# A change to a kernel

A Trainium2 kernel in Tile for eight cores. Each change is traced through the code before it is run; then its result is given, and at the end why.

## The inputs

From the reference program:

~~~python
D_MODEL = 1024
BATCH = 1
SEQ = 1024
DEPTH = 1
CHUNK = 64
Q_BLOCK = 128
ATT_WIDTH = D_MODEL // 2
N_DIFF_HEADS = 4
DIFF_HEAD_DIM = ATT_WIDTH // (2 * N_DIFF_HEADS)
GMLP_WIDTH = D_MODEL - ATT_WIDTH
N_GMLP_GROUPS = 4
GMLP_GROUP_DIM = GMLP_WIDTH // N_GMLP_GROUPS
GMLP_CHUNK = 128
IN_WIDTH = 3 * ATT_WIDTH + 2 * GMLP_WIDTH
D_FF = 2816
CONV_WIDTH = 3
ROPE_THETA = 10000.0
LN_EPS = 1e-5
DEEPNORM_ALPHA = (2 * DEPTH) ** 0.25
DEEPNORM_BETA = (8 * DEPTH) ** -0.25
kernel_name = "hybrid_diffattn_gmlp_convffn_deepnorm"
_first_inputs = setup_float32
_narrow_inputs = setup_float32
~~~

The reference program's inputs, by name, type and shape, before any split over the cores:

~~~text
x: bfloat16 [1, 1024, 1024]
w_in: bfloat16 [1, 1024, 2560]
lambda_q1: bfloat16 [1, 64]
lambda_k1: bfloat16 [1, 64]
lambda_q2: bfloat16 [1, 64]
lambda_k2: bfloat16 [1, 64]
subln_g: bfloat16 [1, 128]
gmlp_ln_g: bfloat16 [1, 512]
gmlp_ln_b: bfloat16 [1, 512]
w_spatial: bfloat16 [1, 4, 128, 128]
b_spatial: bfloat16 [1, 4, 128]
w_out: bfloat16 [1, 1024, 1024]
ln1_g: bfloat16 [1, 1024]
ln1_b: bfloat16 [1, 1024]
w_gate: bfloat16 [1, 1024, 2816]
w_up: bfloat16 [1, 1024, 2816]
conv_w: bfloat16 [1, 3, 2816]
conv_b: bfloat16 [1, 2816]
w_down: bfloat16 [1, 2816, 1024]
ln2_g: bfloat16 [1, 1024]
ln2_b: bfloat16 [1, 1024]
~~~

## The kernel

This version passes the check below.

~~~python
import math
import numpy as np
import ml_dtypes
import concourse.bass as bass
from concourse import mybir
F32 = mybir.dt.float32
BF = mybir.dt.bfloat16
ACT = mybir.ActivationFunctionType
ALU = mybir.AluOpType
AX = mybir.AxisListType
ALPHA = 2.0 ** 0.25
LAMBDA_INIT = 0.8 - 0.6 * math.exp(-0.3 * 0)
EPS = 1e-5
ALL8 = ("core_a", "core_b", "hbm")
GROUPS = [list(range(8))]
NEG = -1e30
def input_shard_spec():
    return {
        "x": (None, ALL8, None),
        "w_gate": (None, None, ALL8),
        "w_up": (None, None, ALL8),
        "conv_w": (None, None, ALL8),
        "conv_b": (None, ALL8),
    }
def _bf(a):
    return np.ascontiguousarray(np.asarray(a, dtype=np.float32).astype(ml_dtypes.bfloat16))
def _tables():
    pos = np.arange(1024, dtype=np.float64)
    inv = 1.0 / (10000.0 ** (np.arange(0, 64, 2, dtype=np.float64) / 64))
    ang = pos[None, :] * inv[:, None]
    cos = np.cos(ang)
    sin = np.sin(ang)
    trig = np.stack([cos, sin], axis=1)
    ident = np.eye(128)
    rot = np.zeros((64, 64))
    for j in range(32):
        rot[j + 32, j] = -1.0
        rot[j, j + 32] = 1.0
    sc = np.ones((1, 128))
    sc[0, :64] = 0.125
    big_r = np.zeros((128, 128))
    big_r[:64, :64] = rot
    big_r[64:, 64:] = rot
    tri = np.triu(np.ones((128, 128)))
    mats = np.stack([ident * sc, big_r * sc, tri], axis=1)
    return _bf(trig), _bf(ident), _bf(mats)
def kernel(tc, ins, outs):
    nc = tc.nc
    out = outs[0]
    trig_np, id_np, mats_np = _tables()
    trig_d = nc.inline_tensor(trig_np, name="trig_const")
    id_d = nc.inline_tensor(id_np, name="id_const")
    mats_d = nc.inline_tensor(mats_np, name="mats_const")
    E = mybir.EngineType
    x = ins["x"][0]
    w_in = ins["w_in"][0]
    pid = nc.sync.partition_id()
    head = pid // 2
    def after(later, earlier, sync=True):
        tc.add_manual_dep(later.ins, earlier.ins.name, mybir.DependencyInfo(
            mybir.DependencyClass.Sync if sync else mybir.DependencyClass.NoSync, mybir.DependencyReason.DATA), reason="order")
    with tc.sbuf_pool(name="sb", bufs=1) as pool, tc.sbuf_pool(name="wk", bufs=2) as work, \
            tc.psum_pool(name="pa", bufs=2) as pa, tc.psum_pool(name="pb", bufs=4) as pb, \
            tc.manual_schedule(engines={E.PE, E.Activation, E.DVE, E.SP, E.Pool}):
        def bank(name, dt=F32, shape=None):
            return pb.tile(shape or [128, 512], dt, name=name, tag="B")
        def wide(name):
            return pa.tile([128, 1024], F32, name=name, tag="A")
        NP, KP = 4, 2
        ident = pool.tile([128, 128], BF, name="ident")
        nc.scalar.dma_start(out=ident[:], in_=id_d[:, :])
        mats = pool.tile([128, 3, 128], BF, name="mats")
        nc.scalar.dma_start(out=mats[:], in_=mats_d[:, :, :])
        nc.scalar.preload_act_table_set("gelu_and_others")
        x_own = pool.tile([128, 1024], BF, name="x_own")
        nc.sync.dma_start(out=x_own[:], in_=x[:, :])
        w_qk = pool.tile([128, 8, 128], BF, name="w_qk")
        w_v = pool.tile([128, 8, 128], BF, name="w_v")
        trig = pool.tile([128, 2, 1024], BF, name="trig")
        nc.sync.dma_start(out=w_qk[:, :, 0:64], in_=w_in[:, bass.ds(pid * 64, 64)].rearrange("(k p) c -> p k c", p=128))
        nc.sync.dma_start(out=w_qk[:, :, 64:128], in_=w_in[:, bass.ds(pid * 64 + 512, 64)].rearrange("(k p) c -> p k c", p=128))
        nc.sync.dma_start(out=trig[0:32], in_=trig_d[:, :, :])
        w_zb = pool.tile([128, 8, 1024], BF, name="w_zb", tag="w_zb")
        w_sp = pool.tile([128, 4, 128], BF, name="w_sp")
        bs_bc = pool.tile([128, 512], BF, name="bs_bc")
        gated = []
        def load_zb(h):
            return nc.sync.dma_start(out=w_zb[:, :, h * 512:h * 512 + 512],
                                     in_=w_in[:, 1536 + h * 512:2048 + h * 512].rearrange("(k p) c -> p k c", p=128))
        gated.append(load_zb(1))
        nc.sync.dma_start(out=w_v[:], in_=w_in[:, bass.ds(head * 128 + 1024, 128)].rearrange("(k p) c -> p k c", p=128))
        nc.sync.dma_start(out=w_sp[:], in_=ins["w_spatial"][0].rearrange("g t s -> t g s"))
        nc.sync.dma_start(out=bs_bc[:], in_=ins["b_spatial"].rearrange("o g t -> o (g t)").broadcast_to([128, 512]))
        load_zb(0)
        w_o = pool.tile([128, 8, 1024], BF, name="w_o")
        for h in (1, 0):
            nc.sync.dma_start(out=w_o[:, 4 * h:4 * h + 4, :],
                              in_=ins["w_out"][0, 512 * h:512 * h + 512, :].rearrange("(k p) c -> p k c", p=128))
        w_g = pool.tile([128, 8, 352], BF, name="w_g")
        w_u = pool.tile([128, 8, 352], BF, name="w_u")
        zero = pool.tile([128, 512], BF, name="zero")
        nc.vector.memset(zero[:], 0.0)
        neghalf = pool.tile([128, 4], F32, name="neghalf")
        nc.vector.memset(neghalf[:], -0.5)
        vec = pool.tile([37, 128], BF, name="vec")
        nc.vector.memset(vec[:], 0.0)
        negm = pool.tile([128, 8, 128], BF, name="negm")
        nc.vector.memset(negm[:], 0.0)
        v_aug = pool.tile([128, 8, 129], BF, name="v_aug")
        nc.vector.memset(v_aug[:, :, 128:129], 1.0)
        eps = pool.tile([128, 1], F32, name="eps")
        nc.vector.memset(eps[:], EPS)
        ones = pool.tile([128, 128], BF, name="ones")
        nc.vector.memset(ones[:], 1.0)
        qk_aug = pool.tile([128, 2, 1024], BF, name="qk_aug")
        nc.gpsimd.memset(qk_aug[64:97, :, :], 0.0)
        nc.gpsimd.memset(qk_aug[64:65, 1, :], 1.0)
        qv = qk_aug[96:97, 0, :].rearrange("p (b c) -> p b c", c=128)
        kv = qk_aug[96:97, 1, :].rearrange("p (b c) -> p b c", c=128)
        o_send = pool.tile([128, 8, 128], BF, name="o_send")
        o_recv = pool.tile([128, 8, 128], BF, name="o_recv")
        x1T_send = pool.tile([128, 8, 128], BF, name="x1T_send")
        KORD = (0, 1, 4, 5, 2, 3, 6, 7)
        h_send = [pool.tile([128, 1024], BF, name=f"h_send{i}") for i in range(3)]
        h_recv = [pool.tile([128, 8, 128], BF, name=f"h_recv{i}") for i in range(3)]
        y_send = pool.tile([128, 1024], BF, name="y_send")
        nc.gpsimd.memset(h_send[2][96:128, :], 0.0)
        xT = pool.tile([128, NP, 8, KP, 128], BF, name="xT", tag="xT")
        xoT = pool.tile([128, 8, 128], BF, name="xoT")
        lamv = pool.tile([128, 4, 64], BF, name="lamv")
        ax = pool.tile([128, 1024], BF, name="ax")
        CB = 25
        pT = pool.tile([128, 8, 1024], BF, name="pT", tag="pT")
        with tc.collective(replica_groups=GROUPS, sems=NP + 1, shared_outs=[xT[:], o_recv[:]]) as cc:
            def warm(n):
                wm = wide("warm")
                for i in range(n):
                    nc.tensor.matmul(wm[:, 0:512], zero[:, 0:128], zero[:], start=True, stop=True)
            warm(4)
            for i in range(NP):
                tp = bank("tp", BF, [128, KP, 128])
                for n in range(KP):
                    k = i * KP + n
                    nc.tensor.transpose(tp[:, n, :], x_own[:, k * 128:k * 128 + 128], ident[:])
                dst = xoT[:, i * KP:i * KP + KP, :]
                if i % 2 == 0:
                    nc.vector.tensor_copy(dst, tp[:])
                else:
                    nc.scalar.copy(dst, tp[:])
                inc = cc.remote_dma_broadcast_einops(xT[:, i], dst, remote_sem=cc.sems[i], repeat="R p k f -> S p R k f")
                cc.wait_inc(cc.sems[i], inc, acquire=[xT[:, i]])
            warm(5)
            nc.vector.tensor_copy(trig[32:64], trig[0:32])
            nc.vector.tensor_copy(trig[64:128], trig[0:64])
            nc.gpsimd.memset(qv[:, :, 0:64], NEG)
            nc.gpsimd.memset(kv[:, :, 64:128], 1.0)
            for i, n in enumerate(["lambda_q1", "lambda_k1", "lambda_q2", "lambda_k2"]):
                nc.gpsimd.dma_start(out=lamv[:, i, :], in_=ins[n][0:1, :].broadcast_to([128, 64]))
            nc.gpsimd.dma_start(out=vec[17:21, :], in_=ins["gmlp_ln_g"][0].rearrange("(k p) -> k p", p=128))
            nc.gpsimd.dma_start(out=vec[21:25, :], in_=ins["gmlp_ln_b"][0].rearrange("(k p) -> k p", p=128))
            nc.gpsimd.dma_start(out=vec[16:17, :], in_=ins["subln_g"][0:1, :])
            nc.gpsimd.dma_start(out=vec[0:8, :], in_=ins["ln1_g"][0].rearrange("(k p) -> k p", p=128))
            nc.gpsimd.dma_start(out=vec[8:16, :], in_=ins["ln1_b"][0].rearrange("(k p) -> k p", p=128))
            for ft, n in ((0, 128), (1, 128), (2, 96)):
                nc.gpsimd.dma_start(out=vec[CB + 3 * ft:CB + 3 + 3 * ft, 0:n], in_=ins["conv_w"][0, :, ft * 128:ft * 128 + n])
            nc.gpsimd.dma_start(out=vec[CB + 9:CB + 11, :], in_=ins["conv_b"][0, 0:256].rearrange("(t f) -> t f", f=128))
            nc.gpsimd.dma_start(out=vec[CB + 11:CB + 12, 0:96], in_=ins["conv_b"][0:1, 256:352])
            nc.gpsimd.tensor_scalar(ax[:], x_own[:], ALPHA, None, ALU.mult)
            def turn(h, qk_ps):
                cs = slice(h * 512, h * 512 + 512)
                qk_sb = work.tile([128, 512], BF, name="qk_sb")
                nc.scalar.copy(qk_sb[:], qk_ps[:])
                qa = work.tile([128, 512], BF, name="qa")
                qb = work.tile([128, 512], BF, name="qb")
                nc.vector.tensor_tensor(qa[:], qk_sb[:], trig[:, 0, cs], ALU.mult)
                nc.vector.tensor_tensor(qb[:], qk_sb[:], trig[:, 1, cs], ALU.mult)
                return qa, qb
            def rope(h, ab):
                cs = slice(h * 512, h * 512 + 512)
                rp = [bank("rq"), bank("rk")]
                for t in range(2):
                    for n in range(2):
                        nc.tensor.matmul(rp[t][0:64, :], mats[:, n, 64 * t:64 * t + 64], ab[n][:], start=(n == 0), stop=(n == 1))
                nc.scalar.copy(qk_aug[0:64, 0, cs], rp[0][0:64, :])
                nc.vector.tensor_copy(qk_aug[0:64, 1, cs], rp[1][0:64, :])
            def v_proj(h, v_ps, b0, b1):
                for b in range(b0, b1):
                    rb = h * 4 + b
                    for k in range(8):
                        nc.tensor.matmul(v_ps[:, b, :], xT[:, k // KP, rb, k % KP, :], w_v[:, k, :],
                                         start=(k == 0), stop=(k == 7))
            def v_copy(h, v_ps):
                nc.vector.tensor_copy(v_aug[:, h * 4:h * 4 + 4, 0:128], v_ps[:])
            def scores(i, s_ps, o):
                qs = slice(i * 128, i * 128 + 128)
                for c0 in range(0, i * 128, 512):
                    c1 = min(c0 + 512, i * 128)
                    nc.tensor.matmul(s_ps[:, o + c0:o + c1], qk_aug[0:65, 0, qs], qk_aug[0:65, 1, c0:c1], start=True, stop=True)
                nc.tensor.matmul(s_ps[:, o + i * 128:o + i * 128 + 128], qk_aug[0:97, 0, qs], qk_aug[0:97, 1, qs], start=True, stop=True)
                nc.vector.tensor_reduce(negm[:, i, 64:65], s_ps[:, o:o + i * 128 + 128], AX.X, ALU.max, negate=True)
            def put_max(i0, i1):
                m_ps = bank("m_ps")
                for i in range(i0, i1):
                    nc.tensor.matmul(m_ps[:, (i - i0) * 128:(i - i0) * 128 + 128], negm[:, i, :], ident[:], start=True, stop=True)
                nc.scalar.copy(qk_aug[64:65, 0, i0 * 128:i1 * 128], m_ps[64:65, 0:(i1 - i0) * 128])
            def probs(js, i0, i1):
                w = (i1 - i0) * 128
                st = bank("st_ps")
                for n, j in enumerate(js):
                    o = n * w
                    ks = slice(j * 128, j * 128 + 128)
                    if j >= i0:
                        d = o + (j - i0) * 128
                        nc.tensor.matmul(st[:, d:d + 128], qk_aug[0:97, 1, ks], qk_aug[0:97, 0, ks], start=True, stop=True)
                        if j + 1 < i1:
                            nc.tensor.matmul(st[:, d + 128:o + w], qk_aug[0:65, 1, ks], qk_aug[0:65, 0, (j + 1) * 128:i1 * 128],
                                             start=True, stop=True)
                    else:
                        nc.tensor.matmul(st[:, o:o + w], qk_aug[0:65, 1, ks], qk_aug[0:65, 0, i0 * 128:i1 * 128], start=True, stop=True)
                if len(js) > 1 and js[-1] <= i0:
                    nc.scalar.activation(pT[:, js[0]:js[-1] + 1, i0 * 128:i1 * 128],
                                         st[:, 0:len(js) * w].rearrange("p (j q) -> p j q", q=w), ACT.Exp)
                else:
                    for n, j in enumerate(js):
                        o = max(j - i0, 0) * 128
                        nc.scalar.activation(pT[:, j, i0 * 128 + o:i1 * 128], st[:, n * w + o:n * w + w], ACT.Exp)
            rec = pool.tile([128, 8], F32, name="rec")
            def attend(i0):
                o_ps = wide("o_ps")[:, 0:512].rearrange("p (n c) -> p n c", n=2)
                for n in range(2):
                    i = i0 + n
                    for j in range(i + 1):
                        nc.tensor.matmul(o_ps[:, n, 0:129], pT[:, j, i * 128:i * 128 + 128], v_aug[:, j, :],
                                         start=(j == 0), stop=(j == i))
                nc.vector.reciprocal(rec[:, i0:i0 + 2], o_ps[:, :, 128])
                nc.vector.tensor_tensor(o_send[:, i0:i0 + 2, :], o_ps[:, :, 0:128],
                                        rec[:, i0:i0 + 2].unsqueeze(2).broadcast_to([128, 2, 128]), ALU.mult)
            lp = pool.tile([128, 2, 64], F32, name="lp")
            ls = pool.tile([128, 2], F32, name="ls")
            le = pool.tile([128, 2], F32, name="le")
            nlam = pool.tile([128, 1], F32, name="nlam")
            qk_ps = [bank("qk0"), bank("qk1")]
            for p in range(NP):
                for h in range(2):
                    for n in range(KP):
                        k = p * KP + n
                        m = nc.tensor.matmul(qk_ps[h][:], w_qk[:, k, :], xT[:, p, 4 * h:4 * h + 4, n, :], start=(k == 0), stop=(k == 7))
                        if p == 0 and h == 0 and n == 0:
                            after(gated[0], m)
                if p < NP - 1:
                    warm(2)
            ab0 = turn(0, qk_ps[0])
            ab1 = turn(1, qk_ps[1])
            rope(0, ab0)
            rope(1, ab1)
            s2, s3, s0, s1 = wide("s_w"), wide("s_w"), bank("s0"), bank("s1")
            scores(2, s2, 0)
            scores(3, s3, 0)
            scores(0, s0, 0)
            scores(1, s1, 0)
            vg = pool.tile([128, 512], F32, name="vg")
            g_ps = bank("g_ps")
            def g_mm(k0, k1):
                for k in range(k0, k1):
                    nc.tensor.matmul(g_ps[:], xoT[:, k, :], w_zb[:, k, 512:1024], start=(k == 0), stop=(k == 7))
            g_mm(0, 4)
            scores(4, wide("s_w"), 0)
            scores(5, wide("s_w"), 0)
            put_max(0, 4)
            g_mm(4, 8)
            nc.scalar.activation(vg[:], g_ps[:], ACT.Gelu)
            nc.scalar.preload_act_table_set("natural_log_exp_and_others")
            scores(6, wide("s_w"), 0)
            v0 = bank("v0", F32, [128, 4, 128])
            v_proj(0, v0, 0, 2)
            scores(7, wide("s_w"), 0)
            put_max(4, 6)
            v_proj(0, v0, 2, 4)
            v_copy(0, v0)
            put_max(6, 8)
            for j in range(4):
                probs([j], 0, 4)
            for js in ([0, 1], [2, 3], [4, 5]):
                probs(js, 4, 6)
            attend(0)
            attend(2)
            wsT = pool.tile([128, 4, 128], BF, name="wsT")
            tpw = bank("tpw", BF, [128, 4, 128])
            for g in range(4):
                nc.tensor.transpose(tpw[:, g, :], w_sp[:, g, :], ident[:])
            nc.vector.tensor_tensor(wsT[:], tpw[:], mats[:, 2, :].unsqueeze(1).broadcast_to([128, 4, 128]), ALU.mult)
            st = pool.tile([128, 4, 6], F32, name="st")
            mv = pool.tile([128, 4, 2], F32, name="mv")
            rs = pool.tile([128, 4], F32, name="rs")
            for g in range(4):
                nc.vector.bn_stats(st[:, g, :], vg[:, g * 128:g * 128 + 128])
            for g in range(4):
                nc.vector.bn_aggr(mv[:, g, :], st[:, g, :])
            nc.gpsimd.tensor_scalar(rs[:], mv[:, :, 1], EPS, None, ALU.add)
            nc.gpsimd.tensor_tensor(rs[:], rs[:], neghalf[:], ALU.pow)
            v1 = wide("v1")[:, 0:512].rearrange("p (b c) -> p b c", b=4)
            v_proj(1, v1, 0, 4)
            v_copy(1, v1)
            for js in ([0, 1], [2, 3], [4, 5], [6, 7]):
                probs(js, 6, 8)
            nc.vector.tensor_tensor(lp[:], lamv[:, 0::2, :], lamv[:, 1::2, :], ALU.mult)
            nc.vector.tensor_reduce(ls[:], lp[:], AX.X, ALU.add)
            nc.scalar.activation(le[:], ls[:], ACT.Exp)
            nc.scalar.preload_act_table_set("gelu_and_others")
            attend(4)
            vec_ps = bank("vec_ps", BF, [128, 64])
            nc.tensor.transpose(vec_ps[:, 0:37], vec[:], ident[0:37, 0:37])
            rw_ps = bank("rw_ps", F32, [128, 4, 128])
            nc.tensor.matmul(rw_ps[:], ones[:], wsT[:], start=True, stop=True)
            vn = pool.tile([128, 4, 128], BF, name="vn")
            for g in range(4):
                nc.vector.tensor_scalar(vn[:, g, :], vg[:, g * 128:g * 128 + 128], mv[:, g, 0:1], rs[:, g:g + 1],
                                        ALU.subtract, ALU.mult)
            cols = pool.tile([128, 37], F32, name="cols")
            nc.vector.tensor_copy(cols[:], vec_ps[:, 0:37])
            attend(6)
            nc.vector.tensor_tensor(nlam[:], le[:, 1:2], le[:, 0:1], ALU.subtract)
            nc.vector.tensor_scalar(nlam[:], nlam[:], -LAMBDA_INIT, None, ALU.add)
            sub_g = pool.tile([128, 1], F32, name="sub_g")
            nc.vector.tensor_scalar(sub_g[:], cols[:, 16:17], 1.0 - LAMBDA_INIT, None, ALU.mult)
            bm = pool.tile([128, 4, 128], F32, name="bm")
            for g in range(4):
                nc.vector.scalar_tensor_tensor(bm[:, g, :], rw_ps[:, g, :], cols[:, 21 + g:22 + g],
                                               bs_bc[:, g * 128:g * 128 + 128], ALU.mult, ALU.add)
            gate_ps = wide("gate_ps")
            for g in range(4):
                nc.tensor.matmul(gate_ps[:, g * 128:g * 128 + 128], vn[:, g, :], wsT[:, g, :], start=True, stop=True)
            inc = cc.remote_dma_broadcast_einops(o_recv[:], o_send[:], remote_sem=cc.sems[NP], rearrange="R p S f -> S p R f")
            o_trig = cc.last_trigger
            cc.wait_inc(cc.sems[NP], inc, acquire=[o_recv[:]])
        d = nc.sync.dma_start(out=w_g[:], in_=ins["w_gate"][0].rearrange("(k p) c -> p k c", p=128))
        after(d, o_trig)
        nc.sync.dma_start(out=w_u[:], in_=ins["w_up"][0].rearrange("(k p) c -> p k c", p=128))
        bc = {}
        for n in ("ln1_g", "ln1_b", "ln2_g", "ln2_b"):
            bc[n] = pool.tile([128, 1024], BF, name=n + "_bc")
            nc.sync.dma_start(out=bc[n][:], in_=ins[n][0:1, :].broadcast_to([128, 1024]))
        x1T = pool.tile([128, NP, 8, KP, 128], BF, name="x1T", tag="xT")
        w_d2 = pool.tile([96, 8, 1024], BF, name="w_d2", tag="pT")
        w_d = pool.tile([128, 8, 2, 1024], BF, name="w_d")
        wd_src = ins["w_down"][0].rearrange("(r f) d -> r f d", r=8)
        with tc.collective(replica_groups=GROUPS, sems=NP + 3, shared_outs=[x1T[:], *[t[:] for t in h_recv]]) as cc:
            sems = list(cc.sems)
            uT_ps = bank("uT_ps", F32, [128, 4, 128])
            for g in range(4):
                for k in range(8):
                    nc.tensor.matmul(uT_ps[:, g, :], w_zb[:, k, g * 128:g * 128 + 128], xoT[:, k, :], start=(k == 0), stop=(k == 7))
            uT = pool.tile([128, 512], BF, name="uT")
            nc.scalar.activation(uT[:].rearrange("p (g t) -> p g t", g=4), uT_ps[:], ACT.Gelu)
            nc.scalar.preload_act_table_set("natural_log_exp_and_others")
            gt = pool.tile([128, 4, 128], BF, name="gt")
            catT = pool.tile([128, 8, 128], BF, name="catT")
            for g in range(4):
                nc.vector.scalar_tensor_tensor(gt[:, g, :], gate_ps[:, g * 128:g * 128 + 128], cols[:, 17 + g:18 + g], bm[:, g, :],
                                               ALU.mult, ALU.add)
            mixs = [bank("mix0"), bank("mix1")]
            for h in range(2):
                nc.tensor.matmul(mixs[h][:], ident[:], ax[:, h * 512:h * 512 + 512], start=True, stop=False)
            def mix_mm(h, k, last=False):
                nc.tensor.matmul(mixs[h][:], catT[:, k, :], w_o[:, k, h * 512:h * 512 + 512], start=False, stop=last)
            od = pool.tile([128, 4, 128], F32, name="od")
            sq = pool.tile([128, 4, 128], BF, name="sq")
            ss = pool.tile([128, 4], F32, name="ss")
            for e in range(2):
                nc.vector.scalar_tensor_tensor(od[:, 2 * e:2 * e + 2, :], o_recv[:, 4 * e + 1:4 * e + 4:2, :], nlam[:],
                                               o_recv[:, 4 * e:4 * e + 3:2, :], ALU.mult, ALU.add)
            for g in range(4):
                nc.vector.scalar_tensor_tensor(sq[:, g, :], od[:, g, :], 1.0, od[:, g, :], ALU.mult, ALU.mult, accum_out=ss[:, g:g + 1])
            nc.scalar.activation(ss[:], ss[:], ACT.Ln, bias=eps[:], scale=1.0 / 128)
            nc.scalar.activation(ss[:], ss[:], ACT.Exp, scale=-0.5)
            nc.vector.tensor_tensor(catT[:, 4:8, :], gt[:], uT[:].rearrange("p (g t) -> p g t", g=4), ALU.mult)
            for h in range(2):
                for k in (4, 5, 6, 7):
                    mix_mm(h, k)
            odn = pool.tile([128, 4, 128], BF, name="odn")
            for g in range(4):
                if g % 2 == 0:
                    nc.vector.tensor_scalar(odn[:, g, :], od[:, g, :], ss[:, g:g + 1], None, ALU.mult)
                else:
                    nc.scalar.activation(odn[:, g, :], od[:, g, :], ACT.Copy, scale=ss[:, g:g + 1])
            tpa = [bank("tpa0", BF, [128, 2, 128]), bank("tpa1", BF, [128, 2, 128])]
            for g in (0, 2, 1, 3):
                nc.tensor.transpose(tpa[g // 2][:, g % 2, :], odn[:, g, :], ident[:])
            nc.vector.tensor_scalar(catT[:, 0:2, :], tpa[0][:], sub_g[:], None, ALU.mult)
            nc.scalar.activation(catT[:, 2:4, :], tpa[1][:], ACT.Copy, scale=sub_g[:])
            for h in range(2):
                for k in range(4):
                    mix_mm(h, k, k == 3)
            warm(6)
            def stats(acc, name):
                s6 = pool.tile([128, 2, 6], F32, name=name + "_s6")
                m2 = pool.tile([128, 2], F32, name=name + "_m2")
                for h in range(2):
                    nc.vector.bn_stats(s6[:, h, :], acc[h][:])
                nc.vector.bn_aggr(m2[:], s6[:])
                rst = pool.tile([128, 1], F32, name=name + "_rst")
                nc.scalar.activation(rst[:], m2[:, 1:2], ACT.Ln, bias=eps[:])
                nc.scalar.activation(rst[:], rst[:], ACT.Exp, scale=-0.5)
                return m2, rst
            m1, rst1 = stats(mixs, "l1")
            nb = pool.tile([128, 1], F32, name="nb")
            nc.vector.scalar_tensor_tensor(nb[:], m1[:, 0:1], -1.0, rst1[:], ALU.mult, ALU.mult)
            xn = pool.tile([128, 1024], BF, name="xn")
            for e in range(2):
                es = slice(e * 256, e * 256 + 256)
                fs = slice(512 + e * 256, 768 + e * 256)
                nc.vector.tensor_scalar(xn[:, es], mixs[0][:, es], m1[:, 0:1], rst1[:], ALU.subtract, ALU.mult)
                nc.scalar.activation(xn[:, fs], mixs[1][:, es], ACT.Identity, bias=nb[:], scale=rst1[:])
            tpx = []
            for i in range(NP):
                tpx.append(bank("tpx", BF, [128, KP, 128]))
                for n in range(KP):
                    k = KORD[i * KP + n]
                    nc.tensor.transpose(tpx[i][:, n, :], xn[:, k * 128:k * 128 + 128], ident[:])
            warm(8)
            for i in range(NP):
                for n in range(KP):
                    q = i * KP + n
                    k = KORD[q]
                    if i % 2 == 0:
                        nc.vector.tensor_scalar(x1T_send[:, q, :], tpx[i][:, n, :], cols[:, k:k + 1], cols[:, 8 + k:9 + k], ALU.mult, ALU.add)
                    else:
                        nc.scalar.activation(x1T_send[:, q, :], tpx[i][:, n, :], ACT.Identity, bias=cols[:, 8 + k:9 + k], scale=cols[:, k:k + 1])
            nc.scalar.preload_act_table_set("silu_and_others")
            for i in range(NP):
                inc = cc.remote_dma_broadcast_einops(x1T[:, i], x1T_send[:, i * KP:i * KP + KP, :], remote_sem=sems[i],
                                                     repeat="R p k f -> S p R k f")
                cc.wait_inc(sems[i], inc, acquire=[x1T[:, i]])
            x_trig = cc.last_trigger
            for r in range(8):
                d = nc.sync.dma_start(out=w_d[:, r, :, :], in_=wd_src[r, 0:256, :].rearrange("(t p) d -> p t d", p=128))
                if r == 0:
                    after(d, x_trig)
            nc.sync.dma_start(out=w_d2[:], in_=wd_src[:, 256:352, :].rearrange("r p d -> p r d"))
            t1 = pool.tile([128, 1024], F32, name="t1", tag="t1")
            ax1 = pool.tile([128, 1024], BF, name="ax1")
            nc.vector.tensor_tensor(t1[:], xn[:], bc["ln1_g"][:], ALU.mult)
            nc.vector.tensor_tensor(t1[:], t1[:], bc["ln1_b"][:], ALU.add)
            nc.vector.tensor_scalar(ax1[:], t1[:], ALPHA, None, ALU.mult)
            def rhs_of(q, h):
                return x1T[:, q // KP, 4 * h:4 * h + 4, q % KP, :]
            for ft, n in ((0, 128), (1, 128), (2, 96)):
                fs = slice(ft * 128, ft * 128 + n)
                gp = wide("gp")
                ups = [bank("up0"), bank("up1")]
                def mm(w, dst, q, h):
                    nc.tensor.matmul(dst, w[:, KORD[q], fs], rhs_of(q, h), start=(q == 0), stop=(q == 7))
                if ft == 0:
                    for p in range(NP):
                        for h in range(2):
                            for q in range(p * KP, p * KP + KP):
                                mm(w_g, gp[0:n, h * 512:h * 512 + 512], q, h)
                        for h in range(2):
                            for q in range(p * KP, p * KP + KP):
                                mm(w_u, ups[h][0:n, :], q, h)
                else:
                    for h in range(2):
                        for q in range(8):
                            mm(w_g, gp[0:n, h * 512:h * 512 + 512], q, h)
                    for h in range(2):
                        for q in range(8):
                            mm(w_u, ups[h][0:n, :], q, h)
                cb = CB + 3 * ft
                yc = work.tile([128, 1024], F32, name="yc")
                nc.scalar.activation(yc[0:n, :], gp[0:n, :], ACT.Identity, bias=cols[0:n, CB + 9 + ft:CB + 10 + ft], scale=cols[0:n, cb + 2:cb + 3])
                nc.vector.scalar_tensor_tensor(yc[0:n, 1:1024], gp[0:n, 0:1023], cols[0:n, cb + 1:cb + 2], yc[0:n, 1:1024], ALU.mult, ALU.add)
                nc.vector.scalar_tensor_tensor(yc[0:n, 2:1024], gp[0:n, 0:1022], cols[0:n, cb:cb + 1], yc[0:n, 2:1024], ALU.mult, ALU.add)
                sg = work.tile([128, 1024], BF, name="sg")
                nc.scalar.activation(sg[0:n, :], yc[0:n, :], ACT.Silu)
                for h in range(2):
                    hs = slice(h * 512, h * 512 + 512)
                    nc.vector.tensor_tensor(h_send[ft][0:n, hs], ups[h][0:n, :], sg[0:n, hs], ALU.mult)
                inc = cc.remote_dma_broadcast_einops(h_recv[ft][:], h_send[ft][:].rearrange("p (s f) -> p s f", s=8),
                                                     remote_sem=sems[NP + ft], rearrange="R p S f -> S p R f")
                cc.wait_inc(sems[NP + ft], inc, acquire=[h_recv[ft][:]])
            nc.scalar.preload_act_table_set("natural_log_exp_and_others")
            dn = [bank("dn0"), bank("dn1")]
            for h in range(2):
                nc.tensor.matmul(dn[h][:], ident[:], ax1[:, h * 512:h * 512 + 512], start=True, stop=False)
            for ft, n in ((0, 128), (1, 128), (2, 96)):
                for h in range(2):
                    hs = slice(h * 512, h * 512 + 512)
                    for r in range(8):
                        wsl = w_d[:, r, ft, hs] if ft < 2 else w_d2[:, r, hs]
                        nc.tensor.matmul(dn[h][:], h_recv[ft][0:n, r, :], wsl, start=False, stop=(ft == 2 and r == 7))
            m2, rst2 = stats(dn, "l2")
            yn = pool.tile([128, 1024], F32, name="yn", tag="t1")
            for h in range(2):
                hs = slice(h * 512, h * 512 + 512)
                nc.vector.scalar_tensor_tensor(yn[:, hs], dn[h][:], m2[:, 0:1], bc["ln2_g"][:, hs], ALU.subtract, ALU.mult)
                nc.vector.scalar_tensor_tensor(y_send[:, hs], yn[:, hs], rst2[:], bc["ln2_b"][:, hs], ALU.mult, ALU.add)
        y_all = pool.tile([128, 8, 1024], BF, name="y_all", tag="w_zb")
        with tc.collective(replica_groups=GROUPS, sems=1, shared_outs=[y_all[:]]) as cc:
            ys = cc.sems[0]
            inc = cc.remote_dma_broadcast_einops(y_all[:], y_send[:], remote_sem=ys, repeat="R p f -> S p R f")
            cc.wait_inc(ys, inc, acquire=[y_all[:]])
            nc.sync.dma_start(out=out[0].rearrange("(r p) d -> p r d", p=128), in_=y_all[:])
~~~

## The check

Each version is built for the chip and then run in the instruction-level simulator with its race detector on. The run must end, and the outputs must be finite and agree with the reference within bounds. A version can fail by a data race, a semaphore race, a deadlock, NaN or inf, wrong values, a read of memory that it has not written, or a refusal by the build. The simulator fills memory that was never written with NaN and refuses most reads of bytes that still belong to an earlier tile. Tile gives a tile its slot at its first write; tiles of one tag take their slots in the order in which the code first writes them, while other ready work may be reordered; a deadlock over slots is found when the kernel is built.

## Change 1, to the kernel above

~~~diff
--- before.py
+++ after.py
@@ -3,6 +3,7 @@
 import ml_dtypes
 import concourse.bass as bass
 from concourse import mybir
+from concourse.replica_groups import get_cc_xor_peer_info
 F32 = mybir.dt.float32
 BF = mybir.dt.bfloat16
 ACT = mybir.ActivationFunctionType
@@ -80,12 +81,12 @@
         nc.sync.dma_start(out=w_qk[:, :, 0:64], in_=w_in[:, bass.ds(pid * 64, 64)].rearrange("(k p) c -> p k c", p=128))
         nc.sync.dma_start(out=w_qk[:, :, 64:128], in_=w_in[:, bass.ds(pid * 64 + 512, 64)].rearrange("(k p) c -> p k c", p=128))
         nc.sync.dma_start(out=trig[0:32], in_=trig_d[:, :, :])
-        w_zb = pool.tile([128, 8, 1024], BF, name="w_zb", tag="w_zb")
+        w_zb = [pool.tile([128, 8, 512], BF, name=f"w_zb{h}", tag=f"w_zb{h}") for h in range(2)]
         w_sp = pool.tile([128, 4, 128], BF, name="w_sp")
         bs_bc = pool.tile([128, 512], BF, name="bs_bc")
         gated = []
         def load_zb(h):
-            return nc.sync.dma_start(out=w_zb[:, :, h * 512:h * 512 + 512],
+            return nc.sync.dma_start(out=w_zb[h][:],
                                      in_=w_in[:, 1536 + h * 512:2048 + h * 512].rearrange("(k p) c -> p k c", p=128))
         gated.append(load_zb(1))
         nc.sync.dma_start(out=w_v[:], in_=w_in[:, bass.ds(head * 128 + 1024, 128)].rearrange("(k p) c -> p k c", p=128))
@@ -262,7 +263,7 @@
             g_ps = bank("g_ps")
             def g_mm(k0, k1):
                 for k in range(k0, k1):
-                    nc.tensor.matmul(g_ps[:], xoT[:, k, :], w_zb[:, k, 512:1024], start=(k == 0), stop=(k == 7))
+                    nc.tensor.matmul(g_ps[:], xoT[:, k, :], w_zb[1][:, k, :], start=(k == 0), stop=(k == 7))
             g_mm(0, 4)
             scores(4, wide("s_w"), 0)
             scores(5, wide("s_w"), 0)
@@ -349,7 +350,7 @@
             uT_ps = bank("uT_ps", F32, [128, 4, 128])
             for g in range(4):
                 for k in range(8):
-                    nc.tensor.matmul(uT_ps[:, g, :], w_zb[:, k, g * 128:g * 128 + 128], xoT[:, k, :], start=(k == 0), stop=(k == 7))
+                    nc.tensor.matmul(uT_ps[:, g, :], w_zb[0][:, k, g * 128:g * 128 + 128], xoT[:, k, :], start=(k == 0), stop=(k == 7))
             uT = pool.tile([128, 512], BF, name="uT")
             nc.scalar.activation(uT[:].rearrange("p (g t) -> p g t", g=4), uT_ps[:], ACT.Gelu)
             nc.scalar.preload_act_table_set("natural_log_exp_and_others")
@@ -489,14 +490,26 @@
                         wsl = w_d[:, r, ft, hs] if ft < 2 else w_d2[:, r, hs]
                         nc.tensor.matmul(dn[h][:], h_recv[ft][0:n, r, :], wsl, start=False, stop=(ft == 2 and r == 7))
             m2, rst2 = stats(dn, "l2")
-            yn = pool.tile([128, 1024], F32, name="yn", tag="t1")
+            nb2 = pool.tile([128, 1], F32, name="nb2")
+            yn = pool.tile([128, 512], F32, name="yn", tag="t1")
+            yb = pool.tile([128, 512], BF, name="yb")
+            nc.vector.scalar_tensor_tensor(yn[:], dn[0][:], m2[:, 0:1], bc["ln2_g"][:, 0:512], ALU.subtract, ALU.mult)
+            nc.vector.scalar_tensor_tensor(nb2[:], m2[:, 0:1], -1.0, rst2[:], ALU.mult, ALU.mult)
+            nc.scalar.activation(yb[:], dn[1][:], ACT.Identity, bias=nb2[:], scale=rst2[:])
+            nc.vector.scalar_tensor_tensor(y_send[:, 0:512], yn[:], rst2[:], bc["ln2_b"][:, 0:512], ALU.mult, ALU.add)
+            nc.vector.tensor_tensor(yb[:], yb[:], bc["ln2_g"][:, 512:1024], ALU.mult)
+            nc.vector.tensor_tensor(y_send[:, 512:1024], yb[:], bc["ln2_b"][:, 512:1024], ALU.add)
+        y_all = [pool.tile([128, 8, 512], BF, name=f"y_all{h}", tag=f"w_zb{h}") for h in range(2)]
+        with tc.collective(replica_groups=GROUPS, sems=2, shared_outs=[y_all[0][:], y_all[1][:]]) as cc:
+            for arm in tc.SwitchCoreId([E.Pool], n=128):
+                rank = arm.logical % 8
+                to = get_cc_xor_peer_info(arm.logical, rank)
+                for h in range(2):
+                    cc.remote_dma(y_all[h][:, rank, :], y_send[:, h * 512:h * 512 + 512], remote_sem=cc.sems[h],
+                                  pid=to.peer_pid, routing_id=to.peer_routing_id, dma_engine_mask=to.peer_dma_mask)
+                if rank == 0:
+                    got = sum(bin(get_cc_xor_peer_info(arm.logical + r, r).peer_dma_mask).count("1") for r in range(8))
+                    for h in range(2):
+                        cc.wait_inc(cc.sems[h], got, acquire=[y_all[h][:]])
             for h in range(2):
-                hs = slice(h * 512, h * 512 + 512)
-                nc.vector.scalar_tensor_tensor(yn[:, hs], dn[h][:], m2[:, 0:1], bc["ln2_g"][:, hs], ALU.subtract, ALU.mult)
-                nc.vector.scalar_tensor_tensor(y_send[:, hs], yn[:, hs], rst2[:], bc["ln2_b"][:, hs], ALU.mult, ALU.add)
-        y_all = pool.tile([128, 8, 1024], BF, name="y_all", tag="w_zb")
-        with tc.collective(replica_groups=GROUPS, sems=1, shared_outs=[y_all[:]]) as cc:
-            ys = cc.sems[0]
-            inc = cc.remote_dma_broadcast_einops(y_all[:], y_send[:], remote_sem=ys, repeat="R p f -> S p R f")
-            cc.wait_inc(ys, inc, acquire=[y_all[:]])
-            nc.sync.dma_start(out=out[0].rearrange("(r p) d -> p r d", p=128), in_=y_all[:])
+                nc.sync.dma_start(out=out[0, :, h * 512:h * 512 + 512].rearrange("(r p) d -> p r d", p=128), in_=y_all[h][:])
~~~

### Trace

**Step 1. The hunks.**
- Import: adds `get_cc_xor_peer_info`.
- `w_zb`: one [128, 8, 1024] tile becomes two [128, 8, 512] tiles, tags `w_zb0` and `w_zb1`; `load_zb(h)` fills `w_zb[h]`.
- `g_mm`: reads `w_zb[1][:, k, :]`.
- `uT_ps` loop: reads `w_zb[0][:, k, g*128:...]`.
- Tail: `yn` shrinks to 512 columns; `nb2` and `yb` are new; half 1 of the last norm goes through ScalarE. `y_all` becomes two tiles on tags `w_zb0`/`w_zb1`. The broadcast becomes `remote_dma` inside `tc.SwitchCoreId([E.Pool], n=128)` with two semaphores, and the store becomes two DMAs.

**Step 2. Do the split weights hold the same columns?** `load_zb(1)` loads columns 1536+512=2048 to 2560, formerly placed at 512:1024, which is what `g_mm` read. `load_zb(0)` loads 1536:2048. In the `uT_ps` loop, g=0 reads 0:128, g=2 reads 256:384 and g=3 reads 384:512, all inside 512. Both loads are traced before their reads, and `after(gated[0], m)` still holds the handle of `load_zb(1)`. The values are unchanged.

**Step 3. Space.** The new bytes per partition are `yb` 1024 and `nb2` 32 after padding. The `t1` slot keeps 4096, since its largest tile is `t1`. The two `w_zb` slots are 8192 each, 16384 as before.

The total is close enough to add up, at 32-byte padding:
- `ident` to `w_u`: 57344.
- `zero` to `qk_aug`: 9824, giving 67168.
- Send and receive buffers through `y_send`: 20480, giving 87648.
- `xT`, `xoT`, `lamv`, `ax`, `pT`: 37376, giving 125024.
- `rec` to `bm`: 7136, giving 132160.
- The four `bc` tiles and `w_d`: 40960, giving 173120.
- `uT` to `odn`: 8224, giving 181344.
- Both stats sets, `nb`, `xn`, `t1`, `ax1`: 8480, giving 189824.
- `nb2` and `yb`: 1056, giving 190880.
- The work pool: 6144 + 8192 + 4096 = 18432, giving 209312.

The Trainium skill's SBUF page gives about 208 KiB usable. The sum leaves about 3,500.

**Step 4. The final norm.** With mean m and reciprocal deviation r, `nb2` is -m·r. `activation(yb, dn[1], Identity, bias=nb2, scale=rst2)` gives dn·r - m·r. The last two VectorE lines multiply by `ln2_g` and add `ln2_b` over 512:1024. Half 0 is the old pair of instructions at h=0. The algebra agrees.

Does the extra rounding matter? `yb` is bf16 before and after the gain: two roundings of relative size about 2^-9, beside an output already rounded to bf16. That is small.

**Step 5. Engines and PSUM.** VectorE reads `dn[0]` for `yn`, and ScalarE reads `dn[1]` for `yb`. Each is a [128, 512] F32 tile, a whole 2 KiB bank, so the two reads meet no common bank. Each instruction has one PSUM tensor. `nb2` is written by VectorE before ScalarE reads it, and `yb` passes ScalarE to VectorE; both are tracked tile dependences outside any critical section. `Identity` is already used after the same table preload in the `xn` code. Nothing faulty appears here.

**Step 6. Where does each core send?** The line is `to = get_cc_xor_peer_info(arm.logical, rank)`, with `rank = arm.logical % 8`. By its name the peer is logical XOR rank.
- Logical 0, rank 0: peer 0, a write to itself into `y_all[h][:, 0, :]`.
- Logical 1, rank 1: 1^1 = 0, slot 1 on core 0.
- Logical 4, rank 4: peer 0, slot 4.
- Logical 7, rank 7: peer 0, slot 7.
- Logical 13, rank 5: 13^5 = 8, the first core of the next group.

Every core therefore sends to the group's first core only. The old `repeat="R p f -> S p R f"` broadcast filled `y_all` on all eight.

**Step 7. Semaphore counts.** For core 0, `got` sums the set mask bits for r = 0 to 7 with arguments `(0 + r, r)`, the same calls the senders make. If each engine in the mask adds one, the wait is met exactly, once per `cc.sems[h]`. The unit of the increment is inside `remote_dma`, which is not printed. Halves 0 and 1 have separate semaphores, so neither half's increments can fill the other's wait. The rank 0 wait also follows its own send on Pool, so it cannot block that send.

**Step 8. Could the senders overwrite `w_zb` on core 0 too early?** `y_all[h]` reuses the `w_zb{h}` slot, whose last readers are `g_mm` and the `uT_ps` loop. Both precede the earlier collective exchanges through the data: every sender's `y_send` needs all cores' `h_send`, and each core's `h_send` needs `x1T`, hence the mix from that core's `uT`. Core 0's reads of `w_zb[0]` feed its `x1T`, without which no core forms `y_send`. `w_zb[1]` feeds `vg`, then `vn`, `gate_ps` and `catT`, on the same path. That order is closed by data.

**Step 9. What do cores 1 to 7 read in the store?** The store is outside the switch and has no rank test: `nc.sync.dma_start(out=out[0, :, h*512:...]..., in_=y_all[h][:])`. Every core runs it, for h=0 and h=1.

On core 1, which instruction wrote its local `y_all[0][:, 0, :]`? Core 0's `remote_dma` went to core 0. Its `y_all[0][:, 1, :]`? Core 1's own send also went to core 0. Slots 2 to 7 go the same way. No write reaches `y_all` on core 1, 4 or 7, and the arm there has no `wait_inc`, being under `if rank == 0`.

The bytes in that slot are those that `load_zb(0)` and `load_zb(1)` put there as `w_zb0` and `w_zb1`. They still belong to the earlier tile, and the simulator refuses such a read. If it let the read through, `out` on seven cores would hold columns of `w_in` in place of the result. The printed lines do not show whether the outputs of all eight cores are compared; the refused read does not depend on that.

**Step 10. Weighing.** The weight split, the space and the norm close; core 0's gather closes subject to `remote_dma`'s unprinted increment unit. What remains is the unguarded store on seven cores of tiles that only core 0 receives. It occurs on every schedule, at the first store, before any comparison of values. The forecast is a read of bytes still holding `w_zb`. The doubt is whether `shared_outs`, unprinted, marks those bytes as written on cores that receive nothing, and whether only core 0's output counts; then the change would pass.

Verdict before the run: it reads memory that it has not written, or goes out of bounds (chance of passing: 32 in 100).

### Result

The version read memory that it had not written, or went out of bounds.

~~~text
concourse.bass_interp.WorkerFailure: Worker process crashed during simulation: 3 (exit code 1), 4 (exit code 1), 5 (exit code 1), 6 (exit code 1), 7 (exit code 1), 8 (exit code 1)
Worker 3 raised RuntimeError: Attempt to read data for sbuf tensor y_all0_942 (id: 95) accessed memory that's potentially conflicting with
- w_zb0_123 (line 84, id: 12)
(The other workers' errors are in this exception's `raised`, and on stderr.)
~~~

## Trying a fix

Step 9 found it: y_all0_942 (id 95) is read while bytes still belong to w_zb0_123 (line 84, id 12). Every core stores, so a repair must deliver both halves everywhere; guarding the store would leave seven cores' outputs unwritten. Both halves share the slip.

~~~diff
--- before.py
+++ after.py
@@ -504,12 +504,12 @@
             for arm in tc.SwitchCoreId([E.Pool], n=128):
                 rank = arm.logical % 8
-                to = get_cc_xor_peer_info(arm.logical, rank)
                 for h in range(2):
-                    cc.remote_dma(y_all[h][:, rank, :], y_send[:, h * 512:h * 512 + 512], remote_sem=cc.sems[h],
-                                  pid=to.peer_pid, routing_id=to.peer_routing_id, dma_engine_mask=to.peer_dma_mask)
-                if rank == 0:
-                    got = sum(bin(get_cc_xor_peer_info(arm.logical + r, r).peer_dma_mask).count("1") for r in range(8))
-                    for h in range(2):
-                        cc.wait_inc(cc.sems[h], got, acquire=[y_all[h][:]])
+                    for r in range(8):
+                        to = get_cc_xor_peer_info(arm.logical, r)
+                        cc.remote_dma(y_all[h][:, rank, :], y_send[:, h * 512:h * 512 + 512], remote_sem=cc.sems[h],
+                                      pid=to.peer_pid, routing_id=to.peer_routing_id, dma_engine_mask=to.peer_dma_mask)
+                got = sum(bin(get_cc_xor_peer_info(arm.logical ^ r, r).peer_dma_mask).count("1") for r in range(8))
+                for h in range(2):
+                    cc.wait_inc(cc.sems[h], got, acquire=[y_all[h][:]])
             for h in range(2):
                 nc.sync.dma_start(out=out[0, :, h * 512:h * 512 + 512].rearrange("(r p) d -> p r d", p=128), in_=y_all[h][:])
~~~

Each core now sends its slot to all eight XOR peers, so every slot of both tiles is filled on every core, and each store waits for its own half's count. No space is added. The risks are the count, which rests on one increment per mask bit, and sixteen sends in each of 128 arms, which may meet an unprinted limit. The existing ordering through the h_send exchange serves all receivers alike, so passing is more likely than not. Chance of passing: 69 in 100.

The patched version passed the check.

The run confirms that, with every core sending to its XOR peers, both stores read delivered bytes; it was not run on a chip. It cures the fault but gives up the gather to one core: each core now makes sixteen sends in place of two. The try's sentence "a repair must deliver both halves everywhere" is too strong: the message asks only that the bytes be written through `y_all` before the read, and no printed line says which cores' outputs are compared. If only the first core's output counts, the store could be guarded instead.

## Why change 1 failed

The rule comes from the message and the stated check: most reads of bytes still owned by an earlier tile are refused, and this store's read is one. Before the change, `repeat="R p f -> S p R f"` filled `y_all` on every core. In change 1 every send goes to the group's first core, while the store outside the switch still reads `y_all[h]` on all eight. The missing `wait_inc` in the other arms is not the cause: no send reaches those cores. On a chip the store of change 1 would likely just copy stale `w_in` bytes on those cores; no wait hangs, because the join of the switch pads the other arms up to the count that the rank 0 arm announces. Not run on a chip.

The trace in hindsight. The forecast was right, and step 9 decided it.

Step 7 is false in "The rank 0 wait also follows its own send on Pool, so it cannot block that send": `wait_inc` by default executes nothing and holds no engine; it makes later accesses of `y_all[h]` wait. The conclusion that the send is not blocked stands.

Step 6 rests on the function's name, and step 7 on the unprinted increment unit; the pass of the patched version agrees with both. Step 9's seven cores were not all confirmed: the message lists six workers, 3 to 8, and does not explain the rest.

The result settles one doubt of step 10: `shared_outs` does not mark the bytes as written. Whether only the first core's output counts stays open, because the patched version delivers the result to every core. The space sum recounts to 209312.

To carry over. When an all-core broadcast becomes sends to one core, check every later read of the destination outside the switch: on a core that receives nothing, either something else has written those bytes through the destination tile itself or the read must be skipped there, above all where the destination reuses an earlier tile's slot.
